# A change to a kernel

A Trainium2 kernel in raw Bass. Each change is traced through the code before it is run; then its result is given, and at the end why.

## The inputs

From the reference program:

~~~python
D_MODEL = 2048
BATCH = 1
SEQ = 2048
DEPTH = 1
CHUNK = 64
MEM_TOKENS = 256
MIX_WIDTH = D_MODEL
A_HEAD_DIM = 64
A_WIDTH = MIX_WIDTH // 2
A_HEADS = A_WIDTH // A_HEAD_DIM
A_KV_HEADS = max(1, A_HEADS // 8)
A_GROUP = A_HEADS // A_KV_HEADS
A_KV_WIDTH = A_KV_HEADS * A_HEAD_DIM
WINDOW = 128
WINDOW_CHUNKS = WINDOW // CHUNK
A_KEYS = WINDOW_CHUNKS * CHUNK
CONV_WIDTH = MIX_WIDTH // 4
CONV_TAPS = 3
MEM_HEADS = 4
MEM_WIDTH = MIX_WIDTH - A_WIDTH - CONV_WIDTH
MEM_HEAD_DIM = MEM_WIDTH // MEM_HEADS
N_BUCKETS = 32
MAX_DISTANCE = WINDOW
EPS = 1e-6
SPLIT_SIZES = (A_WIDTH, A_KV_WIDTH, A_KV_WIDTH, A_WIDTH,
               CONV_WIDTH, CONV_WIDTH, CONV_WIDTH, CONV_WIDTH,
               MEM_WIDTH, MEM_WIDTH)
IN_WIDTH = sum(SPLIT_SIZES)
kernel_name = "hymba_style_swa_sink_shortconv_memxattn_layer"
_drawn_inputs = setup_inputs
def setup_inputs(seed: int = 0) -> dict:
    key = jax.random.key(seed)
    ks = jax.random.split(key, 16)
    f32 = jnp.float32
    x = jax.random.normal(ks[0], (BATCH, SEQ, D_MODEL), f32)
    mem = jax.random.normal(ks[1], (BATCH, MEM_TOKENS, D_MODEL), f32)
    ln_gain = 1.0 + 0.02 * jax.random.normal(ks[2], (DEPTH, D_MODEL), f32)
    w_in = jax.random.normal(ks[3], (DEPTH, D_MODEL, IN_WIDTH), f32) * D_MODEL ** -0.5
    q_norm_a = 1.0 + 0.02 * jax.random.normal(ks[4], (DEPTH, A_HEAD_DIM), f32)
    k_norm_a = 1.0 + 0.02 * jax.random.normal(ks[5], (DEPTH, A_HEAD_DIM), f32)
    sinks = 0.5 * jax.random.normal(ks[6], (DEPTH, A_HEADS), f32)
    conv_w = jax.random.normal(ks[7], (DEPTH, CONV_TAPS, CONV_WIDTH), f32) * CONV_TAPS ** -0.5
    mem_ln_gain = 1.0 + 0.02 * jax.random.normal(ks[8], (DEPTH, D_MODEL), f32)
    w_mem_kv = jax.random.normal(ks[9], (DEPTH, D_MODEL, 2 * MEM_WIDTH), f32) * D_MODEL ** -0.5
    q_norm_m = 1.0 + 0.02 * jax.random.normal(ks[10], (DEPTH, MEM_HEAD_DIM), f32)
    k_norm_m = 1.0 + 0.02 * jax.random.normal(ks[11], (DEPTH, MEM_HEAD_DIM), f32)
    w_out = jax.random.normal(ks[12], (DEPTH, MIX_WIDTH, D_MODEL), f32) * MIX_WIDTH ** -0.5
    rel_bias = 0.5 * jax.random.normal(ks[13], (N_BUCKETS, A_HEADS), f32)
    return {"x": x, "mem": mem, "ln_gain": ln_gain, "w_in": w_in,
            "q_norm_a": q_norm_a, "k_norm_a": k_norm_a, "sinks": sinks, "conv_w": conv_w,
            "mem_ln_gain": mem_ln_gain, "w_mem_kv": w_mem_kv, "q_norm_m": q_norm_m,
            "k_norm_m": k_norm_m, "w_out": w_out, "rel_bias": rel_bias}
def setup_inputs(seed=0):
    import zlib
    import numpy as np
    out = dict(_drawn_inputs(seed))
    spreads = {}
    factors = {'ln_gain': 4.698,
     'q_norm_a': 57.51,
     'k_norm_a': 49.679,
     'sinks': 8.0,
     'mem_ln_gain': 41.3,
     'q_norm_m': 40.006,
     'k_norm_m': 40.375,
     'rel_bias': 8.0}
    for name, (base, spread) in spreads.items():
        noise = np.random.default_rng([zlib.crc32(name.encode()), seed]).standard_normal(out[name].shape)
        drawn = base * np.exp(spread * noise) if base else spread * noise
        out[name] = __import__('jax').numpy.asarray(drawn.astype(out[name].dtype))
    for name, factor in factors.items():
        out[name] = (out[name] * factor).astype(out[name].dtype)
    return out
~~~

## The kernel

This version passes the check below. Parts that the changes do not touch are left out, as marked.

~~~python
import itertools
import math
from contextlib import ExitStack
import numpy as np
import concourse.bass as bass
from concourse import mybir
F32 = mybir.dt.float32
F32R = mybir.dt.float32r
ALU = mybir.AluOpType
ACT = mybir.ActivationFunctionType
AX = mybir.AxisListType
P = 128
D = 2048
SEQ = 2048
MEM = 256
A_HEAD, A_KV = 64, 2
CHUNK = 64
KEYS = 2 * CHUNK
# ... lines 19 to 22 left out
TOK = 512
GROUPS = SEQ // TOK
KT = D // P
TT = TOK // P
CHUNKS = TOK // CHUNK
SLOT = 1024
HALF = SLOT // 2
KV_SLOTS, SB_SLOTS = 4, 8
Q_A, KV_A, G_A, B_C, C_C, X_C, G_C, Q_M, G_M = 0, 1024, 1280, 2304, 2816, 3328, 3840, 4352, 4864
TOKEN_BLOCKS = ("KV", "QA0", "QA1", "QM")
BLOCKS = ["KV", "QA0", "QA1", "QM", "C", "X", "B"]
# ... lines 34 to 37 left out
USES = len(BLOCKS)
MEM_USES = 2
MEM_DONE = 2
DONE = 3 * USES
# ... lines 42 to 53 left out
UNIT_AT = {17 + 2 * c: ("A", 0, c) for c in range(8)}
UNIT_AT.update({33 + 2 * c: ("A", 1, c) for c in range(8)})
UNIT_AT.update({34 + 2 * n: ("M", n // 2, n % 2) for n in range(8)})
UNIT_SLOTS = sorted(UNIT_AT)
UNIT = [UNIT_AT[s] for s in UNIT_SLOTS]
UNITS = len(UNIT)
LOCAL = [8 * a + c if kind == "A" else None for kind, a, c in UNIT]
LOCAL_UNITS = 2 * CHUNKS
LAST_LOCAL = max(u for u in range(UNITS) if UNIT[u][0] == "A")
FIRST_OF = {0: 0, 1: UNIT.index(("A", 1, 0)), 2: UNIT.index(("M", 0, 0))}
SCORES_AT = {s: u for u, s in enumerate(UNIT_SLOTS)}
MOVE_POS = {GROUP_SLOTS * g + s + 6: (g, u) for g in range(GROUPS) for s, u in SCORES_AT.items()}
# ... lines 66 to 71 stand in the diff
_s = 0
for _j, _b in enumerate(BLOCKS):
    _s += KV_SLOTS if _b == "KV" else SB_SLOTS
    LAST_SLOT[_s - 1] = (_j, _b)
# ... lines 76 to 86 left out
REL = KEYS + CHUNK - 1
ROW = REL + 1
PRODUCTS = (("A11", "B11"), ("S2", "T2"), ("A12", "B21"), ("S3", "T3"), ("S1", "T1"), ("A22", "T4"),
# ... lines 90 to 92 left out
HALF_K = KT // 2
PRODUCT_SLOTS = 4
PAIR_SLOTS = len(PRODUCTS) * PRODUCT_SLOTS
# ... lines 96 to 107 stand in the diff
X_RSQRT_AT = {4: 0, 7: 1, 10: 2, 13: 3}
X_SCALE_AT = {5: 0, 8: 1, 10: 2, 14: 3}
# ... lines 110 to 118 left out
LAST_LOAD_POS = {51: ("low", 0), 53: ("top", 1), 55: ("low", 2), 57: ("low", 1), 58: ("low", 3)}
HALF_LOAD_AT = {(0, 6): 0, (0, 12): 5, (0, 15): 4, (0, 18): 1, (0, 22): 2, (0, 26): 7, (1, 2): 6,
# ... lines 121 to 131 stand in the diff
def bucket_one_hot():
    rel = np.arange(REL) - (KEYS - 1)
# ... lines 134 to 140 left out
def program(nc, x, mem, ln_gain, w_in, q_norm_a, k_norm_a, sinks, conv_w, mem_ln_gain, w_mem_kv,
# ... lines 142 to 146 left out
    with ctx:
        def sb(name, shape, dt=F32):
            return ctx.enter_context(nc.sbuf_tensor(name, shape, dt))
        def bank(name, shape):
            return ctx.enter_context(nc.psum_tensor(name, shape, F32))
        def sem(name):
            return ctx.enter_context(nc.semaphore(name))
# ... lines 154 to 156 left out
        ungated = nc.alloc_sbuf_tensor_at("ungated", [P, KT, TOK], F32, offset=mix_at)
        early = nc.alloc_sbuf_tensor_at("early", [P, KT, TOK], F32, offset=mix_at + KT * TOK * 4)
# ... lines 159 to 200 left out
        vecs = sb("vecs", [P, VECS])
        mem_gain, gain = vecs[:, MEM_GAIN:MEM_GAIN + KT], vecs[:, GAIN:GAIN + KT]
# ... lines 203 to 209 stand in the diff
        neg_sink = sb("neg_sink", [P, 8])
        prev_mask = sb("prev_mask", [P, 1])
# ... lines 212 to 216 left out
        k_mean = sb("k_mean", [P, 8])
        k_scale = sb("k_scale", [P, 8])
# ... lines 219 to 237 stand in the diff
        vecs_ready = sem("vecs_ready")
        c_dma = sem("c_dma")
        c_pool = sem("c_pool")
        c_dve = sem("c_dve")
# ... lines 242 to 249 left out
        dense_done = sem("dense_done")
        bank_free = [sem(f"bank_free{b}") for b in range(4)]
# ... lines 252 to 280 left out
        q_squared = sem("q_squared")
# ... lines 282 to 285 left out
        biased = sem("biased")
# ... lines 287 to 290 left out
        exped = sem("exped")
        denom_ready = sem("denom_ready")
        inverted = sem("inverted")
        probs_ready = sem("probs_ready")
        turned = sem("turned")
        moved = [sem(f"moved{i}") for i in range(2)]
        probs_t_ready = sem("probs_t_ready")
        valued = sem("valued")
# ... lines 299 to 304 stand in the diff
        half_in = [sem(f"half_in{n}") for n in range(8)]
        x_gained = sem("x_gained")
# ... lines 307 to 318 left out
        sums_read = sem("sums_read")
        stage_in = sem("stage_in")
        resid_added = sem("resid_added")
        stored = {c: sem(f"stored_{c}") for c in ("c11", "c12", "c21", "c22")}
        block = ctx.enter_context(nc.Block())
        OUT_DONE = GROUPS * 3 * USES + MEM_DONE
        def product_stands(eng, r, i, t):
# ... lines 326 to 328 left out
            else:
                eng.wait_ge(half_used, 2 * (OUT_BASE + PRODUCT_SLOTS * (n + 1)))
# ... lines 331 to 334 left out
        def gating(r):
            return r % 4 < 2
# ... lines 337 to 371 left out
        def reads_of(r):
            return sum(READS_A_PAIR - 4 * gating(n) for n in range(r))
        def reads_in(r, i):
            return 4 * (i - (gating(r) and i > 2))
# ... lines 376 to 379 left out
        def sums_to(j):
            per_pair = 2 * PRODUCT_SLOTS * 3
            r, at = j // PAIR_SLOTS, j % PAIR_SLOTS
            done = sum(2 for a in range(at + 1) if PRODUCTS[a // PRODUCT_SLOTS][0] in ("S3", "S1", "S4"))
            return per_pair * r + done
# ... lines 385 to 387 left out
        def sums_stand(eng, done, b, slots):
            if b < 3:
# ... lines 390 to 396 stand in the diff
        def q_blocks(kind):
            return slice(12, 16) if kind == 2 else slice(4 * kind, 4 * kind + 4)
        def flat(rows, kind):
            return rows[:, q_blocks(kind), :].rearrange("p b t -> p (b t)")
        def mem_query(i, head):
            return flat(early, 2).rearrange("p (i h x) -> p i h x", i=4, h=M_HEADS)[:, i, head, :]
        def a_query(a, c, p):
            rows = slice(64 * (p // 2), 64 * (p // 2) + 64)
            return flat(early, a).rearrange("p (i t x) -> p i t x", i=4, t=TT)[
# ... lines 406 to 412 left out
        def regions_scored(eng, g, kq):
            if kq == 0:
                eng.wait_ge(scored, g * UNITS + 8)
            elif kq == 1:
                eng.wait_ge(scored, g * UNITS + LAST_LOCAL + 1)
            elif kq == 2:
                eng.wait_ge(conv_step, (g + 1) * CONV_STEPS)
            else:
                eng.wait_ge(scored, g * UNITS + UNITS)
# ... lines 422 to 428 left out
        def top_load(eng, kq):
            eng.wait_ge(h_stored, 16 * TT * GROUPS)
# ... lines 431 to 451 left out
        def _(sp):
            def weights(slot_mod, count, first, src):
                if not first:
                    sp.wait_ge(lo_ready, 2 * (count - 3))
                sp.dma_start(raw[:, slot_mod, :].rearrange("p (j c) -> p j c", c=src.shape[1]),
# ... lines 457 to 462 stand in the diff
            def store_queries(g, kind):
                sp.wait_ge(q_turned, g * 3 + kind + 1)
                sp.wait_ge(q_in[kind], 16 * g)
                sp.dma_start(q_rows[kind].rearrange("i (c j) x -> (i c) (j x)", j=4),
                             flat(ungated, kind)).then_inc(q_out[kind], 16)
            def load_queries(g, kind):
                sp.wait_ge(q_out[kind], 16 * (g + 1))
                sp.dma_start(flat(early, kind).rearrange("p (i x) -> p i x", i=4),
# ... lines 471 to 474 left out
            def vec(row, n, src):
                sp.dma_start(vec_rows[row:row + n, :], src).then_inc(vecs_in, 16)
# ... lines 477 to 482 left out
            for i, src in enumerate((q_norm_a, k_norm_a)):
                sp.dma_start(vec_rows[NORMS + i:NORMS + i + 1, :].rearrange("o (h d) -> o h d", h=2),
                             src.unsqueeze(1).broadcast_to([1, 2, A_HEAD])).then_inc(vecs_in, 16)
# ... lines 486 to 491 left out
            sp.dma_start(rel_tab[:, :], rel_bias).then_inc(c_dma, 16)
            sp.dma_start(sink[:, :], sinks).then_inc(c_dma, 16)
            sp.dma_start(gain_of[:, :], gain_rows).then_inc(c_dma, 16)
            for s in range(4, MEM_SLOTS):
                if s in FIRST_X_LOAD_AT:
                    tile = FIRST_X_LOAD_AT[s]
                    sp.dma_start(first_rows(2 + tile), rows_in(x, tile)).then_inc(first_in[tile], 16)
                if s == BIAS_IN_AT:
                    sp.wait_ge(bias_out, 16)
# ... lines 501 to 560 left out
        def _(pool):
# ... lines 562 to 587 left out
            def t_sum(g, n, first):
                done = 4 * (SB_SLOTS * g + n)
# ... lines 590 to 630 left out
            def add_resid(r, to, t, made, loaded):
                pool.wait_ge(sums_read, reads_of(r) + made)
                pool.wait_ge(stage_in, 64 * nth_pair(r) + loaded)
                nc.gpsimd.tensor_tensor(to[:, t, :], to[:, t, :], stage[:, t, :],
                                        ALU.add).then_inc(resid_added, 1)
            def mix(r, block, first, end):
                quarter, rows = gated_rows(r, block)
                gates = {"c11": stage, "c22": u3, "c21": p1, "c12": u2}[block]
                if first == 0:
                    pool.wait_ge(half_in[quarter + 4 * (block[1] == "2")], 16 * (r // 4) + 16)
                for t in range(first, end):
                    pool.wait_ge(silu_ready, 16 * nth_pair(r) + MIXED_COUNT[block] + t + 1)
                    to = rows[:, 4 * quarter + t, :]
                    nc.gpsimd.tensor_tensor(to, gates[:, t, :], to, ALU.mult).then_inc(mixed, 1)
            for j in range(OUT_SLOTS):
                if j + 2 < OUT_SLOTS:
# ... lines 647 to 653 stand in the diff
                    continue
                if at in (9, 10):
# ... lines 656 to 664 left out
        def _(act):
# ... lines 666 to 672 left out
            for b in (2, 3):
                act.sem_inc(bank_free[b], MEM_USES)
# ... lines 675 to 682 left out
            def x_load(g, n):
# ... lines 684 to 688 left out
                if n == 1:
                    act.wait_ge(rows_stored, 64 * g)
# ... lines 691 to 709 left out
            def x_scale_of(g, n):
                act.wait_ge(x_rstd, 2 + TT + g * TT + n + 1)
                act.wait_ge(x_squares, 2 + TT + g * TT + n + 1)
                nc.scalar.activation(x_bufs[n % 2], x_bufs[n % 2], ACT.Copy,
                                     scale=x_scale[:, 0:1]).then_inc(x_scaled, 1)
# ... lines 715 to 753 left out
            def rows_store(g, quarter):
                if quarter == 2:
                    for b in range(4):
                        act.wait_ge(bank_free[b], (g + 1) * USES + MEM_USES)
                else:
                    act.wait_ge(o_ready, g * UNITS + {0: 8, 1: LAST_LOCAL + 1, 3: UNITS}[quarter] + 1)
                act.dma_start(half_rows[4 * quarter:4 * quarter + 4, :, TOK * g:TOK * g + TOK]
                              .rearrange("b p t -> p b t"),
                              ungated[:, 4 * quarter:4 * quarter + 4, :]).then_inc(rows_stored, 16)
# ... lines 763 to 777 left out
            def values_kv(g, slots):
                act.wait_ge(valued, g * UNITS + 1)
# ... lines 780 to 790 left out
            def evacuate(j, name, g, slots):
                done = g * DONE + MEM_DONE + 3 * j
                if name == "KV":
                    values_kv(g, slots)
                elif name in TOKEN_BLOCKS:
                    rows = early[:, q_blocks(j - 1), :]
                    if name == "QM":
                        act.wait_ge(h_stored, 16 * TT * (g + 1))
                    for t in range(4):
# ... lines 800 to 816 stand in the diff
                    nc.scalar.activation(ungated[:, 8 + b, :], early[:, 8 + b, :], ACT.Copy,
                                         scale=taps[:, 2, b:b + 1]).then_inc(conv_first, 1)
            def softmax_exp(g, u):
                U = g * UNITS + u
                if UNIT[u][0] == "M":
                    act.wait_ge(shifted, U + 1)
                    act.wait_ge(turned, U + 1)
                    for h in range(2):
                        e = nc.scalar.activation(probs[:, u % 2, 256 * h:256 * h + 256],
                                                 ps_t[:, 256 * h:256 * h + 256], ACT.Exp,
                                                 bias=shift[:, h:h + 1],
# ... lines 828 to 834 stand in the diff
                                                 accum_out=total[:, p:p + 1])
                e.then_inc(exped, 1)
            def probs_high(g, u):
                U = g * UNITS + u
                act.wait_ge(moved[u % 2], g * 768 + (u // 2) * 64 + 64)
                if LOCAL[u]:
                    act.wait_ge(valued, g * UNITS + LOCAL.index(LOCAL[u] - 1) + 2)
                else:
                    act.wait_ge(valued, g * UNITS + 1)
                nc.scalar.activation(pt_hi[:, :], probs_t[:, u % 2, :, :].rearrange("p a q -> p (a q)"),
                                     ACT.Copy).then_inc(pt_high, 1)
            def attention_out(g, u):
                U = g * UNITS + u
                act.wait_ge(valued, U + 2)
# ... lines 849 to 871 left out
            for s in range(MEM_SLOTS):
                if s == SB_SLOTS - 1:
                    act.wait_ge(x_rstd, 2)
                    for m in range(2):
                        act.wait_ge(half_used, 2 * SB_SLOTS) if m else act.wait_ge(dense_done, 1)
                        nc.scalar.activation(stage[:, 2 + m, :], acc[m][:, :], ACT.Copy,
                                             scale=mem_scale[:, m:m + 1]).then_inc(bank_free[m], 1)
# ... lines 879 to 900 left out
            def a_high(j, h):
# ... lines 902 to 921 left out
                else:
                    act.wait_ge(t_stored, 16 * SB_SLOTS * GROUPS)
                if j in (2, 3):
                    act.wait_ge(o_ready, GROUPS * UNITS + 1)
                nc.scalar.activation(in_32s(a_parts(j, h)[0]), a_source(j, h),
                                     ACT.Copy).then_inc(a_hi_ready, 1)
            for g in range(GROUPS):
                base = g * GROUP_SLOTS + MEM_SLOTS
                last = g == GROUPS - 1
                for s in range(GROUP_SLOTS):
# ... lines 932 to 940 left out
                    if s in LAST_SLOT:
                        evacuate(*LAST_SLOT[s], g, base + s + 1)
# ... lines 943 to 952 stand in the diff
                        t_load(g, T_LOAD_AT[s])
# ... lines 954 to 964 left out
                    if not last and s in H_LOAD_AT:
# ... lines 966 to 973 stand in the diff
                gp = nth_pair(r)
                if block == "c11":
# ... lines 976 to 980 left out
                for t in range(TT):
# ... lines 982 to 985 left out
                    else:
                        i = {"c22": 4, "c21": 5, "c12": 6}[block]
                        act.wait_ge(sums_read, reads_of(r) + reads_in(r, i) - 4 + t + 1)
# ... lines 989 to 993 left out
            for j in range(OUT_SLOTS):
                r, at = j // PAIR_SLOTS, j % PAIR_SLOTS
                n = nth_pair(r)
                if at == 1 and r and not gating(r - 1):
                    act.wait_ge(sums_read, reads_of(r))
                    act.dma_start(rows_of(out, r - 1, 0, 1), u2[:, :, :]).then_inc(stored["c12"], 16)
# ... lines 1000 to 1031 left out
                if at == 14:
                    act.wait_ge(sums_read, reads_of(r) + 8)
                    act.dma_start(rows_of(out, r, 0, 0), stage[:, :, :]).then_inc(stored["c11"], 16)
                if at == 16:
                    act.wait_ge(stored["c11"], 16 * n + 16)
                    act.dma_start(stage[:, :, :], rows_of(x, r, 1, 1)).then_inc(stage_in, 16)
                if at == 20:
                    act.wait_ge(resid_added, 12 * n + 8)
                    act.dma_start(stage[:, :, :], rows_of(x, r, 1, 0)).then_inc(stage_in, 16)
# ... lines 1041 to 1047 stand in the diff
                act.wait_ge(sums_read, reads_of(PAIRS) - TT + t + 1)
                rows, cols = out_block(PAIRS - 1, 0, 1)
                act.dma_start(out[rows, cols].rearrange("(t p) c -> t p c", p=P)[t], u2[:, t, :]
                              ).then_inc(stored["c12"], 16)
            for c in ("c11", "c21", "c22"):
                act.wait_ge(stored[c], 16 * PAIRS // 2)
            act.wait_ge(stored["c12"], 16 * (PAIRS // 2 - 1 + TT))
        @block.vector
        def _(dve):
            dve.sem_inc(x_flipped, 1)
            nc.vector.memset(keys[:, :, :], 0.0).then_inc(c_dve, 1)
            nc.vector.memset(v_carry[:, :], 0.0).then_inc(c_dve, 1)
            nc.vector.memset(carry[:, :, :], 0.0).then_inc(c_dve, 1)
            nc.vector.memset(prev_mask[:, :], MASKED).then_inc(unmasked, 1)
            dve.wait_ge(c_dve, 3)
            def first_mean(tile):
# ... lines 1064 to 1066 left out
                nc.vector.tensor_scalar(x_mean[:, 1:2], x_sq[:, 0:1], 1.0 / D, EPS,
                                        ALU.mult, ALU.add).then_inc(x_meaned, 1)
            def first_scale(tile):
                dve.wait_ge(x_rstd, tile + 1)
                rows = first_rows(tile)
                nc.vector.tensor_scalar(rows, rows, x_scale[:, 0:1], None,
                                        ALU.mult).then_inc(x_scaled, 1)
# ... lines 1074 to 1090 left out
            def x_mean_of(g, n):
                dve.wait_ge(x_squares, 2 + TT + g * TT + n + 1)
                nc.vector.tensor_scalar(x_mean[:, 1:2], x_sq[:, 0:1], 1.0 / D, EPS,
                                        ALU.mult, ALU.add).then_inc(x_meaned, 1)
# ... lines 1095 to 1155 left out
            def query_means(g, kind):
                n = QCOLS[kind]
                dve.wait_ge(q_squared, g * 3 + kind + 1)
                nc.vector.tensor_reduce(
                    q_sq[:, 0:n], ungated[:, q_blocks(kind), :].rearrange(
                        "p t (h d) -> p (t h) d", h=n // 4), AX.X, ALU.add).then_inc(q_summed, 1)
                dve.wait_ge(q_summed, g * 3 + kind + 1)
                nc.vector.tensor_scalar(q_mean[:, 0:n], q_sq[:, 0:n], n / 4 / 512, EPS,
                                        ALU.mult, ALU.add).then_inc(q_meaned, 1)
# ... lines 1165 to 1186 left out
            def probs_low(g, u):
                dve.wait_ge(pt_high, g * LOCAL_UNITS + LOCAL[u] + 1)
                nc.vector.tensor_tensor(pt_lo[:, :],
                                        probs_t[:, u % 2, :, :].rearrange("p a q -> p (a q)"),
                                        pt_hi[:, :].bitcast(F32), ALU.subtract).then_inc(probs_t_ready, 1)
            def attention_sum(g, u):
                dve.wait_ge(o_low, g * LOCAL_UNITS + LOCAL[u] + 1)
                a, c = UNIT[u][1:]
                hi = ps_o[0:64, :].rearrange("p (b h e q) -> p h b e q", b=4, h=2, e=2)
                for h in range(2):
                    o = ungated[64 * h:64 * h + 64, 4 * a:4 * a + 4, CHUNK * c:CHUNK * c + CHUNK
                                ].rearrange("p b (e q) -> p b e q", e=2)
# ... lines 1199 to 1204 stand in the diff
                    conv_block(g, CONV_UNIT[s])
            def softmax(g, u):
                U = g * UNITS + u
                kind, a, c = UNIT[u]
                dve.wait_ge(scored, U + 1)
                pb = probs[:, u % 2, :]
                if kind == "M":
                    n, w = 2, 256
                    nc.vector.tensor_reduce(shift[:, 0:2],
# ... lines 1214 to 1222 stand in the diff
                        last = nc.vector.tensor_tensor(
                            pb[:, 256 * half:256 * half + 256], pair_bank(2 * half)[:, 0:256],
                            bias[:, 4 * a + 2 * half:4 * a + 2 * half + 2, :].rearrange(
                                "p b k -> p (b k)"), ALU.add)
                    last.then_inc(biased, 1)
                    dve.wait_ge(biased, A + 1)
                    if c == 0:
                        dve.wait_ge(unmasked, min(g, 1) + 1)
                        prev = pb.rearrange("p (b k) -> p b k", b=4)[:, :, 0:CHUNK]
# ... lines 1232 to 1259 stand in the diff
                    ).then_inc(turned, 1)
            def conv_block(g, b):
                u, y = early[:, 8 + b, :], ungated[:, 8 + b, :]
                done = g * CONV_STEPS + 2 * b
                def link(ins, n):
                    ins.then_inc(conv_step, 1)
                    dve.wait_ge(conv_step, done + n)
                dve.wait_ge(conv_first, 4 * g + b + 1)
                link(nc.vector.scalar_tensor_tensor(
                    out=y[:, 1:], in0=u[:, 0:TOK - 1], scalar=taps[:, 1, b:b + 1], in1=y[:, 1:],
                    op0=ALU.mult, op1=ALU.add), 1)
# ... lines 1271 to 1290 stand in the diff
                    values_low(g, slots)
                elif name == "X":
                    dve.wait_ge(h_stored, 16 * TT * (g + 1))
                    for b in range(4):
                        dve.wait_ge(bank_free[b], g * USES + MEM_USES + j)
                        sums_stand(dve, done, b, slots)
                        nc.vector.tensor_tensor(early[:, 8 + b, :], acc[b][:, :],
                                                ungated[:, 8 + b, :], ALU.mult
                                                ).then_inc(bank_free[b], 1)
                elif name == "B":
                    for b in range(4):
                        sums_stand(dve, done, b, slots)
                        y = ungated[:, 8 + b, :]
                        nc.vector.tensor_tensor(y, acc[b][:, :], y, ALU.mult).then_inc(bank_free[b], 1)
# ... lines 1305 to 1318 left out
            for i, width in enumerate((A_HEAD, M_HEAD)):
                nc.vector.scalar_tensor_tensor(
                    out=key_gain[:, i:i + 1], in0=norm_in[:, 2 * i:2 * i + 1],
                    scalar=width ** -0.5, in1=norm_in[:, 2 * i + 1:2 * i + 2],
                    op0=ALU.mult, op1=ALU.mult).then_inc(c_dve, 1)
            dve.wait_ge(c_dve, 5)
            def mem_raw():
                for m in range(2):
                    dve.wait_ge(bank_free[m], 1)
# ... lines 1328 to 1338 left out
            for half in range(2):
                dve.wait_ge(k_turned, half + 1)
                nc.vector.tensor_scalar(mem_k[:, :, P * half:P * half + P],
                                        (ps_o if half == 0 else ps_z)[:, :].rearrange(
                                            "p (h k) -> p h k", h=4),
                                        key_gain[:, 1:2], None, ALU.mult).then_inc(mem_ready, 1)
            for k in range(FIRST_TURNS[K_TURN_MEM][-1] + 1, KT):
                first_low(k)
# ... lines 1347 to 1353 stand in the diff
                name, k = PRODUCTS[i][0], 2 * s + h
                s2 = a_tile(r, "low", k)
                if name == "S3":
                    ins = (a_tile(r, "low", HALF_K + k), s2, ALU.subtract)
                elif name == "S1":
                    ins = (a_tile(r, "top", k), s2, ALU.add)
                elif name == "S4":
                    if gating(r):
# ... lines 1362 to 1364 left out
                    ins = (a_tile(r, "top", HALF_K + k), s2, ALU.subtract)
# ... lines 1366 to 1369 left out
                nc.vector.tensor_tensor(in_32s(s_sum[:, h, :]), *ins).then_inc(s_made, 1)
# ... lines 1371 to 1375 left out
            def s2_tiles(r, n):
                k0 = 2 * k_order(r, 1)[n]
                if gating(r):
                    for kq in (k0 // 4, 2 + k0 // 4):
                        dve.wait_ge(low_in[kq], 16 * (r // 4) + 16)
                    dve.wait_ge(top_in[k0 // 4], 16 * (r // 4) + 16)
                else:
                    dve.wait_ge(mixed, 32 * (r // 4) + (24 if k0 >= 4 else 28))
                for k in (k0, k0 + 1):
                    low = a_tile(r, "low", k)
                    nc.vector.tensor_tensor(low, low, a_tile(r, "top", k),
                                            ALU.subtract).then_inc(s2_step, 1)
                for k in (k0, k0 + 1):
                    low = a_tile(r, "low", k)
                    dve.wait_ge(s2_step, 16 * (r // 2) + 4 * n + (k - k0) + 1)
                    nc.vector.tensor_tensor(low, low, a_tile(r, "low", HALF_K + k),
                                            ALU.add).then_inc(s2_step, 1)
            def combine(r, i):
                out_to, addend = {1: (u2, p1), 2: (stage, stage), 3: (u3, p1), 4: (u3, u3), 5: (p1, p1),
                                  6: (u2, u2)}[i]
                if i == 1:
                    dve.wait_ge(p1_kept, 4 * r + 4)
# ... lines 1398 to 1403 stand in the diff
                    elif i == 4:
                        dve.wait_ge(resid_added, 12 * nth_pair(r) + 8)
                    elif i == 5:
                        dve.wait_ge(resid_added, 12 * nth_pair(r) + 12)
                for t in range(TT):
                    product_stands(dve, r, i, t)
                    nc.vector.tensor_tensor(out_to[:, t, :], product_banks(r, i)[t][:, :],
                                            addend[:, t, :], ALU.add).then_inc(sums_read, 1)
            for g in range(GROUPS):
                base = g * GROUP_SLOTS + MEM_SLOTS
                last = g == GROUPS - 1
                for s in range(GROUP_SLOTS):
# ... lines 1416 to 1418 left out
                    if s in LAST_SLOT:
                        evacuate(*LAST_SLOT[s], g, base + s + 1)
                    if s == KV_SLOTS:
                        def kv_raw():
                            dve.wait_ge(v_hi, g * 4 + 4)
                        key_means(stage[:, 2, :], stage[:, 3, :], A_HEAD, g + 2, kv_raw)
# ... lines 1425 to 1433 stand in the diff
                        turn_probs(g, SCORES_AT[s])
# ... lines 1435 to 1452 left out
            for j in range(OUT_SLOTS):
                r, at = j // PAIR_SLOTS, j % PAIR_SLOTS
                if at in COMBINE_AT and (j or at):
                    i = COMBINE_AT[at]
                    if i != 2 or not gating(r):
                        combine(r - (i == 6), i)
                if j + 2 < OUT_SLOTS:
                    for h in range(2):
# ... lines 1461 to 1468 stand in the diff
            pe.sem_inc(turned, 2)
            pe.sem_inc(valued, 1)
# ... lines 1471 to 1482 left out
            def feature_slot(s, par, count, uses):
                edge_slot = s == 0 or s == SB_SLOTS - 1
                pe.wait_ge(lo_ready, 2 * count + (2 if edge_slot else 1))
                for h, kk, b in in_order(1, 4, edge_slot):
                    if s == 0 and h == 0:
                        pe.wait_ge(bank_free[b], uses)
# ... lines 1489 to 1498 left out
            def token_slot(s, slots, par, count, uses, hi, lo, tiles):
# ... lines 1500 to 1504 left out
                for h, kk, t in in_order(inner, tiles, edge_slot):
                    if s == 0 and uses is not None and h == kk == 0:
                        pe.wait_ge(bank_free[t], uses)
# ... lines 1508 to 1549 left out
            def before_product(r, i, t):
                if i == 2:
                    pe.wait_ge(p1_kept, 4 * r + t + 1)
                elif i > 2:
                    if i == 4 and gating(r):
                        pe.wait_ge(silu_ready, 16 * nth_pair(r) + t + 1)
                    else:
                        pe.wait_ge(sums_read, reads_of(r) + (reads_in(r, i - 2) - 4) + t + 1)
                elif r:
# ... lines 1559 to 1565 stand in the diff
                    pe.wait_ge(bank_free[t], GROUPS * USES + MEM_USES)
            def mem_turn(quad):
# ... lines 1568 to 1582 left out
            def scores(g, u):
                U = g * UNITS + u
                kind, a, c = UNIT[u]
                which = 2 if kind == "M" else a
                if u == FIRST_OF[which]:
                    pe.wait_ge(q_in[which], 16 * (g + 1))
                    if which == 0:
                        pe.wait_ge(k_ready, g * 2 + 2)
# ... lines 1591 to 1606 stand in the diff
                                                a_query(a, c, p),
                                                keys[rows, a, CHUNK * c:CHUNK * c + KEYS],
                                                start=True, stop=True)
                last.then_inc(scored, 1)
            def values(g, u):
                U = g * UNITS + u
                kind, a, c = UNIT[u]
                if kind == "M":
                    pe.wait_ge(moved[u % 2], g * 768 + (u // 2) * 64 + 64)
                else:
                    pe.wait_ge(probs_t_ready, g * LOCAL_UNITS + LOCAL[u] + 2)
# ... lines 1618 to 1627 left out
                else:
                    if LOCAL[u] == 0:
# ... lines 1630 to 1632 left out
                    last = nc.tensor.matmul(ps_o[:, :], v, pt_lo[:, :], start=False, stop=True)
                last.then_inc(valued, 1)
# ... lines 1635 to 1641 stand in the diff
                last.then_inc(k_turned, 1)
            for quad in range(4):
# ... lines 1644 to 1726 left out
~~~

## The check

Each version is built for the chip and then run in the instruction-level simulator with its race detector on. The run must end, and the outputs must be finite and agree with the reference within bounds. A version can fail by a data race, a semaphore race, a deadlock, NaN or inf, wrong values, a read of memory that it has not written, or a refusal by the build. The simulator fills memory that was never written with NaN and refuses most reads of bytes that still belong to an earlier tile.

## Change 1, to the kernel above

~~~diff
--- before.py
+++ after.py
@@ -66,6 +66,7 @@
 SPLIT_AT = {s + 2: u for s, u in SCORES_AT.items() if UNIT[u][0] == "A"}
 VALUES_AT = {s + 3: u for s, u in SCORES_AT.items()}
 CONV_FIRST_AT = 44
+EDGES_AT = 8
 CONV_UNIT = {45: 0, 47: 1}
 CONV_AT = {49: 2, 50: 3}
 LAST_SLOT = {}
@@ -96,12 +97,15 @@
 PAIRS = 8
 GATE_COLUMNS = ((G_A, G_A + 512), (G_C, G_M))
 OUT_SLOTS = PAIRS * PAIR_SLOTS
-COMBINE_AT = {8: 1, 13: 2, 16: 3, 20: 4, 24: 5, 0: 6}
+COMBINE_AT = {8: 1, 13: 2, 20: 4, 0: 6}
+COMBINE_LATE_AT = {17: 3, 25: 5}
 READS_A_PAIR = 4 * (len(PRODUCTS) - 1)
-SILU_AT = {12: "c11", 21: "c22", 25: "c21"}
+SILU_AT = {12: "c11", 21: "c22", 26: "c21"}
 MIX_AT = {13: ("c11", 0, 2), 14: ("c11", 2, 4), 21: ("c22", 0, 3), 22: ("c22", 3, 4),
-          26: ("c21", 0, 2), 27: ("c21", 2, 4)}
-LAST_SILU_AT, LAST_MIX_AT = 1, {2: (0, 2), 3: (2, 4)}
+          27: ("c21", 0, 2)}
+LAST_SILU_AT = 1
+LAST_MIX_AT = {0: ("c21", 2, 4), 2: ("c12", 0, 2), 3: ("c12", 2, 4)}
+S2_EARLY_AT = 27
 MIXED_COUNT = {"c11": 0, "c22": 4, "c21": 8, "c12": 12}
 X_LOAD_AT = {1: 0, 4: 1, 7: 2, 10: 3}
 X_SQUARE_AT = {3: 0, 6: 1, 9: 2, 12: 3}
@@ -121,11 +125,11 @@
                 (1, 6): 3}
 X_HALF_LOAD_AT = {(2, 4): 0, (2, 6): 1, (2, 8): 2, (2, 23): 3, (3, 4): 4, (3, 6): 5, (3, 8): 6,
                   (3, 23): 7}
-T_LOAD_AT = {7: 0, 11: 1, 16: 2, 21: 3, 27: 4, 33: 5, 38: 6, 43: 7}
-T_SUM_AT = {8: (0, 0), 9: (0, 2), 13: (1, 0), 14: (1, 2), 17: (2, 0), 18: (2, 2), 22: (3, 0), 23: (3, 2),
+T_LOAD_AT = {7: 0, 11: 1, 18: 2, 23: 3, 27: 4, 33: 5, 38: 6, 43: 7}
+T_SUM_AT = {8: (0, 0), 9: (0, 2), 15: (1, 0), 16: (1, 2), 20: (2, 0), 21: (2, 2), 24: (3, 0), 25: (3, 2),
             29: (4, 0), 30: (4, 2), 34: (5, 0), 35: (5, 2), 39: (6, 0), 40: (6, 2), 44: (7, 0),
             45: (7, 2)}
-T_STORE_AT = {10: 0, 15: 1, 19: 2, 25: 3, 31: 4, 36: 5, 41: 6, 47: 7}
+T_STORE_AT = {10: 0, 17: 1, 22: 2, 26: 3, 31: 4, 36: 5, 41: 6, 47: 7}
 ROWS_STORE_AT = {36: 0}
 ROWS_STORE_NEXT = {1: (1, 3, 2)}
 ROWS_STORE_LATE = {4: 1, 5: 3, 6: 2}
@@ -203,7 +207,8 @@
         taps = vecs[:, TAPS:TAPS + 12].rearrange("p (t b) -> p t b", t=3)
         norm_in = vecs[:, NORMS:NORMS + 4]
         carry = sb("carry", [P, 4, 2])
-        edge = sb("edge", [P, 3, 4])
+        edge = sb("edge", [P, 4, 2])
+        edge_of = sb("edge_of", [P, 4])
         gain_of = sb("gain_of", [P, 4 * KT])
         key_gain = sb("key_gain", [P, 2])
         sink = sb("sink", [P, 8])
@@ -219,19 +224,18 @@
         q_sq = sb("q_sq", [P, 32])
         q_mean = sb("q_mean", [P, 32])
         q_scale = sb("q_scale", [P, 32])
-        neg_max = sb("neg_max", [P, 4])
         shift = sb("shift", [P, 4])
         sink_in = sb("sink_in", [P, 4])
-        sink_exp = sb("sink_exp", [P, 4])
         total = sb("total", [P, 4])
         denom = sb("denom", [P, 4])
-        inverse = sb("inverse", [P, 4])
         rel_tab = sb("rel_tab", [BUCKETS, 16])
         acc = [bank(f"acc{b}", [P, 512]) for b in range(4)]
         ps_s = bank("ps_s", [P, 512])
         ps_t = bank("ps_t", [P, 512])
         ps_o = bank("ps_o", [P, 512])
         ps_z = bank("ps_z", [P, 512])
+        inverse, neg_max = ps_z[:, 256:260], ps_z[:, 260:264]
+        sink_exp, sink_p = ps_z[:, 264:268], ps_z[:, 268:276]
         mem_gain_in = sem("mem_gain_in")
         vecs_in = sem("vecs_in")
         vecs_turned = sem("vecs_turned")
@@ -299,6 +303,7 @@
         o_ready = sem("o_ready")
         conv_first = sem("conv_first")
         conv_step = sem("conv_step")
+        edge_step = sem("edge_step")
         silu_ready = sem("silu_ready")
         mixed = sem("mixed")
         rows_stored = sem("rows_stored")
@@ -390,7 +395,7 @@
                 eng.wait_ge(dense_done, done + b + 1)
             else:
                 eng.wait_ge(half_used, 2 * slots)
-        CONV_STEPS = 2 * 4 + 4
+        CONV_STEPS = 2 * 4 + 2
         PAIR_ORDER = (0, 2, 1, 3)
         def pair_bank(p):
             return ps_s if p < 2 else ps_z
@@ -457,6 +462,8 @@
                              src.rearrange("(j p) c -> p j c", p=P)).then_inc(raw_in[slot_mod], 16)
             def move_probs(g, u):
                 sp.wait_ge(turned, g * UNITS + u + 3)
+                if g or u >= 2:
+                    sp.wait_ge(valued, g * UNITS + u)
                 for i in range(4):
                     sp.dma_start(probs_t[:, u % 2, i, :], blocks_t[32 * i:32 * i + 32, u % 2, :, :]
                                  ).then_inc(moved[u % 2], 16)
@@ -647,7 +654,7 @@
                     low((j + 2) % 4, OUT_BASE + j + 2)
                 r, at = j // PAIR_SLOTS, j % PAIR_SLOTS
                 if r and gating(r - 1) and at in LAST_MIX_AT:
-                    mix(r - 1, "c12", *LAST_MIX_AT[at])
+                    mix(r - 1, *LAST_MIX_AT[at])
                 if gating(r):
                     if at in MIX_AT:
                         mix(r, *MIX_AT[at])
@@ -800,17 +807,19 @@
                         sums_stand(act, done, t, slots)
                         nc.scalar.activation(rows[:, t, :], acc[t][:, :],
                                              ACT.Copy).then_inc(bank_free[t], 1)
-                    for t in range(4):
-                        act.wait_ge(bank_free[t], g * USES + MEM_USES + j + 1)
-                    act.wait_ge(rows_stored, 64 * g)
-                    nc.scalar.activation(flat(ungated, j - 1), flat(early, j - 1),
-                                         ACT.Square).then_inc(q_squared, 1)
                 elif name == "C":
                     act.wait_ge(x_flipped, (g + 1) * TT + 1)
                     for b in range(4):
                         sums_stand(act, done, b, slots)
                         nc.scalar.activation(ungated[:, 8 + b, :], acc[b][:, :],
                                              ACT.Copy).then_inc(bank_free[b], 1)
+            def query_squares(j, name, g):
+                if name in TOKEN_BLOCKS and name != "KV":
+                    for t in range(4):
+                        act.wait_ge(bank_free[t], g * USES + MEM_USES + j + 1)
+                    act.wait_ge(rows_stored, 64 * g)
+                    nc.scalar.activation(flat(ungated, j - 1), flat(early, j - 1),
+                                         ACT.Square).then_inc(q_squared, 1)
             def conv_latest_tap(g):
                 for b in range(4):
                     act.wait_ge(bank_free[b], g * USES + MEM_USES + 6)
@@ -828,7 +837,7 @@
                                                  accum_out=total[:, h:h + 1])
                 else:
                     act.wait_ge(sink_ready, g * LOCAL_UNITS + LOCAL[u] + 1)
-                    nc.scalar.activation(sink_exp[:, :], sink_in[:, :], ACT.Exp)
+                    nc.scalar.activation(sink_exp, sink_in[:, :], ACT.Exp)
                     for p in range(4):
                         s = probs[:, u % 2, P * p:P * p + P]
                         e = nc.scalar.activation(s, s, ACT.Exp, bias=shift[:, p:p + 1],
@@ -943,10 +952,14 @@
                     if s == CONV_FIRST_AT:
                         conv_latest_tap(g)
                     high((s + 2) % 4, base + s + 2)
+                    if s in LAST_SLOT:
+                        query_squares(*LAST_SLOT[s], g)
                     if s in VALUES_AT:
                         attention_out(g, VALUES_AT[s])
                     if s in SPLIT_AT:
                         probs_high(g, SPLIT_AT[s])
+                    if s in X_SCALE_AT:
+                        x_scale_of(g, X_SCALE_AT[s])
                     if s in T_STORE_AT:
                         t_store(g, T_STORE_AT[s])
                     if s in T_LOAD_AT:
@@ -966,8 +979,6 @@
                         h_load(act, g, H_LOAD_AT[s])
                     if s in SCORES_AT:
                         softmax_exp(g, SCORES_AT[s])
-                    if s in X_SCALE_AT:
-                        x_scale_of(g, X_SCALE_AT[s])
                     if s in X_SQUARE_AT:
                         x_square(g, X_SQUARE_AT[s])
             def gate_silu(r, block):
@@ -1041,7 +1052,7 @@
                 if at == 21:
                     act.wait_ge(sums_read, reads_of(r) + 16)
                     act.dma_start(rows_of(out, r, 1, 1), u3[:, :, :]).then_inc(stored["c22"], 16)
-                if at == 25:
+                if at == 27:
                     act.wait_ge(sums_read, reads_of(r) + 20)
                     act.dma_start(rows_of(out, r, 1, 0), p1[:, :, :]).then_inc(stored["c21"], 16)
             for t in range(TT):
@@ -1199,6 +1210,8 @@
                     last = nc.vector.tensor_tensor(o, hi[:, h], o, ALU.add)
                 last.then_inc(o_ready, 1)
             def beside_exp(g, s):
+                if s in SPLIT_AT:
+                    probs_low(g, SPLIT_AT[s])
                 if s in Q_TURN_UNIT:
                     turn_queries(g, *Q_TURN_UNIT[s])
                 if s in CONV_UNIT:
@@ -1214,9 +1227,10 @@
                                             ps_t[:, :].rearrange("p (h k) -> p h k", h=2), AX.X,
                                             ALU.max, negate=True).then_inc(shifted, 1)
                     dve.wait_ge(exped, U + 2)
-                    nc.vector.reciprocal(inverse[:, 0:2], total[:, 0:2]).then_inc(inverted, 1)
+                    inv = ps_t[:, 0:2]
+                    nc.vector.reciprocal(inv, total[:, 0:2]).then_inc(inverted, 1)
                 else:
-                    n, w = 4, KEYS
+                    n, w, inv = 4, KEYS, inverse
                     A = g * LOCAL_UNITS + LOCAL[u]
                     dve.wait_ge(turned, U + 1)
                     for half in range(2):
@@ -1232,28 +1246,28 @@
                         nc.vector.tensor_scalar(prev, prev, prev_mask[:, 0:1], None,
                                                 ALU.add).then_inc(masked, 1)
                         dve.wait_ge(masked, g * 2 + a + 1)
-                    nc.vector.tensor_reduce(neg_max[:, :], pb.rearrange("p (b k) -> p b k", b=4),
+                    nc.vector.tensor_reduce(neg_max, pb.rearrange("p (b k) -> p b k", b=4),
                                             AX.X, ALU.max, negate=True).then_inc(maxed, 1)
                     dve.wait_ge(maxed, A + 1)
-                    nc.vector.tensor_tensor(shift[:, :], neg_max[:, :],
+                    nc.vector.tensor_tensor(shift[:, :], neg_max,
                                             neg_sink[:, 4 * a:4 * a + 4], ALU.min).then_inc(shifted, 1)
                     dve.wait_ge(shifted, U + 1)
-                    nc.vector.tensor_tensor(sink_in[:, :], sink[:, 4 * a:4 * a + 4], shift[:, :],
+                    nc.vector.tensor_tensor(sink_in[:, :], sink_p[:, 4 * a:4 * a + 4], shift[:, :],
                                             ALU.add).then_inc(sink_ready, 1)
                     beside_exp(g, UNIT_SLOTS[u])
                     dve.wait_ge(exped, U + 2)
-                    nc.vector.tensor_tensor(denom[:, :], total[:, :], sink_exp[:, :],
+                    nc.vector.tensor_tensor(denom[:, :], total[:, :], sink_exp,
                                             ALU.add).then_inc(denom_ready, 1)
                     dve.wait_ge(denom_ready, A + 1)
-                    nc.vector.reciprocal(inverse[:, :], denom[:, :]).then_inc(inverted, 1)
+                    nc.vector.reciprocal(inverse, denom[:, :]).then_inc(inverted, 1)
                 dve.wait_ge(inverted, U + 1)
                 pv = pb.rearrange("p (b k) -> p b k", b=n)
-                nc.vector.tensor_tensor(pv, pv, inverse[:, 0:n].unsqueeze(2).broadcast_to([P, n, w]),
+                nc.vector.tensor_tensor(pv, pv, inv.unsqueeze(2).broadcast_to([P, n, w]),
                                         ALU.mult).then_inc(probs_ready, 1)
             def turn_probs(g, u):
                 dve.wait_ge(probs_ready, g * UNITS + u + 1)
                 if g or u >= 2:
-                    dve.wait_ge(valued, g * UNITS + u)
+                    dve.wait_ge(moved[u % 2], g * 768 + (u // 2) * 64)
                 nc.vector.transpose(
                     blocks_t[:, u % 2, :, :].rearrange("p j (b a) -> p j b a", b=4),
                     probs[:, u % 2, :].rearrange("p (b c j) -> p j b c", b=4, j=4)
@@ -1271,20 +1285,23 @@
                 link(nc.vector.scalar_tensor_tensor(
                     out=y[:, 2:], in0=u[:, 0:TOK - 2], scalar=taps[:, 0, b:b + 1], in1=y[:, 2:],
                     op0=ALU.mult, op1=ALU.add), 2)
+            def edge_products(g):
+                dve.wait_ge(conv_step, g * CONV_STEPS)
+                nc.vector.tensor_tensor(edge[:, :, 1], taps[:, 0, :], carry[:, :, 1],
+                                        ALU.mult).then_inc(edge_step, 1)
+                nc.vector.tensor_tensor(edge[:, :, 0], taps[:, 1, :], carry[:, :, 1],
+                                        ALU.mult).then_inc(edge_step, 1)
+                nc.vector.tensor_tensor(edge_of[:, :], taps[:, 0, :], carry[:, :, 0],
+                                        ALU.mult).then_inc(edge_step, 1)
+                dve.wait_ge(edge_step, 4 * g + 3)
+                nc.vector.tensor_tensor(edge[:, :, 0], edge[:, :, 0], edge_of[:, :],
+                                        ALU.add).then_inc(edge_step, 1)
             def conv_edges(g):
-                y = ungated[:, 8:12, :]
-                done = g * CONV_STEPS + 8
-                def link(ins, n):
-                    ins.then_inc(conv_step, 1)
-                    dve.wait_ge(conv_step, done + n)
-                nc.vector.tensor_tensor(edge[:, 0, :], taps[:, 1, :], carry[:, :, 1], ALU.mult)
-                nc.vector.tensor_tensor(edge[:, 1, :], taps[:, 0, :], carry[:, :, 0], ALU.mult)
-                link(nc.vector.tensor_tensor(edge[:, 2, :], taps[:, 0, :], carry[:, :, 1],
-                                             ALU.mult), 1)
-                nc.vector.tensor_tensor(y[:, :, 1], y[:, :, 1], edge[:, 2, :], ALU.add)
-                link(nc.vector.tensor_tensor(y[:, :, 0], y[:, :, 0], edge[:, 0, :], ALU.add), 2)
-                link(nc.vector.tensor_tensor(y[:, :, 0], y[:, :, 0], edge[:, 1, :], ALU.add), 3)
-                link(nc.vector.tensor_copy(carry[:, :, :], early[:, 8:12, TOK - 2:TOK]), 4)
+                y = ungated[:, 8:12, 0:2]
+                dve.wait_ge(edge_step, 4 * g + 4)
+                nc.vector.tensor_tensor(y, y, edge[:, :, :], ALU.add).then_inc(conv_step, 1)
+                nc.vector.tensor_copy(carry[:, :, :], early[:, 8:12, TOK - 2:TOK]).then_inc(conv_step, 1)
+                dve.wait_ge(conv_step, (g + 1) * CONV_STEPS)
             def evacuate(j, name, g, slots):
                 done = g * DONE + MEM_DONE + 3 * j
                 if name == "KV":
@@ -1347,7 +1364,8 @@
             dve.wait_ge(c_dma, 64)
             nc.vector.tensor_scalar(neg_sink[:, :], sink[:, :], -1.0, None,
                                     ALU.mult).then_inc(c_dve, 1)
-            dve.wait_ge(c_dve, 6)
+            nc.vector.tensor_copy(sink_p, sink[:, :]).then_inc(c_dve, 1)
+            dve.wait_ge(c_dve, 7)
             dve.wait_ge(bias_in, 16 * BIAS_LOADS)
             def a_sum(j, h):
                 r, i, s = j // PAIR_SLOTS, j % PAIR_SLOTS // PRODUCT_SLOTS, j % PRODUCT_SLOTS
@@ -1398,6 +1416,8 @@
                     buffer_free(dve, r, "c12")
                 elif i == 3:
                     buffer_free(dve, r, "c22")
+                elif i == 4 and gating(r):
+                    dve.wait_ge(sums_read, reads_of(r) + reads_in(r, 3))
                 elif not gating(r):
                     if i == 2:
                         dve.wait_ge(stage_in, 64 * nth_pair(r) + 32)
@@ -1425,9 +1445,11 @@
                         key_scale(stage[:, 2, :], 8, A_HEAD, g + 2)
                     if s == K_TURN_SLOT:
                         keys_in(g)
+                    if s == EDGES_AT:
+                        edge_products(g)
                     if s in VALUES_AT and UNIT[VALUES_AT[s]][0] == "A":
                         attention_sum(g, VALUES_AT[s])
-                    if s in SPLIT_AT:
+                    if s in SPLIT_AT and s not in SCORES_AT:
                         probs_low(g, SPLIT_AT[s])
                     if s in SCORES_AT:
                         softmax(g, SCORES_AT[s])
@@ -1461,8 +1483,12 @@
                         a_sum(j + 2, h)
                     for h in range(2):
                         a_low(j + 2, h)
-                if r % 2 == 0 and 1 <= at <= PRODUCT_SLOTS:
+                if at in COMBINE_LATE_AT:
+                    combine(r, COMBINE_LATE_AT[at])
+                if r % 2 == 0 and (2 - gating(r)) <= at <= PRODUCT_SLOTS:
                     s2_tiles(r, at - 1)
+                if r % 4 == 1 and at == S2_EARLY_AT:
+                    s2_tiles(r + 1, 0)
             combine(PAIRS - 1, 6)
         @block.tensor
         def _(pe):
@@ -1559,7 +1585,7 @@
                     pe.wait_ge(sums_read, reads_of(r - 1) + reads_in(r - 1, 5 + i) - 4 + t + 1)
                 elif i == 0:
                     if t < 3:
-                        pe.wait_ge(exped, GROUPS * UNITS + 1)
+                        pe.wait_ge(probs_ready, GROUPS * UNITS)
                     else:
                         pe.wait_ge(o_ready, GROUPS * UNITS + 1)
                 else:
@@ -1591,16 +1617,20 @@
                     if which == 2:
                         pe.wait_ge(mem_ready, 2)
                 if kind == "M":
-                    if (a, c) == (0, 0):
-                        pe.wait_ge(exped, g * UNITS + 1)
-                    else:
-                        pe.wait_ge(exped, g * UNITS + UNIT.index(("M", (2 * a + c - 1) // 2, 1 - c)) + 2)
+                    if (a, c) != (0, 0):
+                        pe.wait_ge(probs_ready,
+                                   g * UNITS + UNIT.index(("M", (2 * a + c - 1) // 2, 1 - c)) + 1)
+                    elif g:
+                        pe.wait_ge(probs_ready, g * UNITS)
                     for h in range(2):
                         head = 2 * c + h
                         last = nc.tensor.matmul(ps_t[:, 256 * h:256 * h + 256], mem_query(a, head),
                                                 mem_k[:, head, :], start=True, stop=True)
                 else:
-                    pe.wait_ge(biased, g * LOCAL_UNITS + LOCAL[u])
+                    if LOCAL[u]:
+                        pe.wait_ge(probs_ready, g * UNITS + LOCAL.index(LOCAL[u] - 1) + 1)
+                    elif g:
+                        pe.wait_ge(probs_ready, (g - 1) * UNITS + LAST_LOCAL + 1)
                     for p in PAIR_ORDER:
                         rows = slice(64 * (p // 2), 64 * (p // 2) + 64)
                         last = nc.tensor.matmul(pair_bank(p)[:, P * (p % 2):P * (p % 2) + P],
@@ -1635,7 +1665,8 @@
             def turn_keys(g):
                 pe.wait_ge(k_normed, g + 2)
                 pe.wait_ge(x_free, 8 + KT)
-                pe.wait_ge(exped, g * UNITS + 1)
+                if g:
+                    pe.wait_ge(probs_ready, g * UNITS)
                 for t in range(TT):
                     last = nc.tensor.transpose(ps_t[:, P * t:P * t + P],
                                                stage[:, 2, P * t:P * t + P], ident[:, :])
~~~

### Trace

1. Inventory, in diff order.
 - Constants: `EDGES_AT`; `COMBINE_AT` split with `COMBINE_LATE_AT`; `SILU_AT`, `MIX_AT`, `LAST_MIX_AT`, `S2_EARLY_AT`; the `T_*_AT` tables.
 - Buffers: `edge` is reshaped and `edge_of` added. `inverse`, `neg_max`, `sink_exp` and new `sink_p` lie in `ps_z` columns 256:276. Semaphore `edge_step` is new and `CONV_STEPS` becomes 10.
 - SP: `move_probs` gains a `valued` wait. Pool: generic last mix.
 - ACT: `query_squares` follows `high`; `sink_exp` is in PSUM; `x_scale_of` is earlier; the c21 store goes 25 to 27.
 - DVE: `probs_low` enters `beside_exp`; M uses `ps_t[:, 0:2]`; `turn_probs` waits `moved`; edges are rewritten; `c_dve` reaches 7; combine 4 gains a wait; `s2_tiles` moves.
 - PE: score, key-turn and first-product waits move to `probs_ready`.

2. Operand legality. `neg_max` (PSUM) with `neg_sink` (SBUF), `sink_p` with `shift`, `total` with `sink_exp`, and `pv` with `inv` each have one PSUM tensor input. The Trainium skill's PSUM page allows VectorE one PSUM input and requires 4-byte writes; all are F32. ACT may write PSUM. The operands are legal.

3. Does the score matmul erase the small columns? Local scores write `ps_z` columns 0:256 with `start=True`. The PSUM page says the first matmul clears bits over the bank, not data. Columns 256:276 keep their bytes, and DVE/ACT read data without regard to those bits. `sink_p` is written after DVE has read all of `ps_z` for `mem_k`, and after the remaining `first_low` calls. DVE then waits `c_dve` 7 = 3 memsets + 2 gains + `neg_sink` + the copy. No printed later user before the output phase covers columns 268:276; the memory and values bodies are partly left out.

4. Do engines collide in bank `ps_z`? Unit u: PE scores, DVE adds bias, writes `neg_max`, reads `sink_p`; `sink_ready` releases ACT's `sink_exp`. DVE then runs `beside_exp`, whose printed parts are in SBUF, and waits `exped` U+2 before reading `sink_exp`. PE's next local score waits `LOCAL.index(LOCAL[u] - 1) + 1`. For slot 19 that is `probs_ready` 1; for slot 35 (local 9) it follows unit index 8 and asks for 9. The first local of group 1 asks for `LAST_LOCAL + 1`. The multiply reading `inverse` posts `probs_ready`, so PE enters only afterwards.

5. `ps_t`: the M reciprocal writes columns 0:2 after `exped`, so ACT has read them. For n = 2a+c the next M score waits for the preceding M unit's `probs_ready`. M(0,0) and `turn_keys` in g>0 wait for `g * UNITS`. In g=0 the removed value was `exped` 1, where the unit formula U+2 implies one initial count, so it protected no unit. The first output products wait `probs_ready` 96, or `o_ready` for t=3. The bank uses are ordered.

6. Does `probs_low` lose calls? SPLIT slots are 19, 21, ..., 49. SCORES slots contain odd 17..47, all type A, and even 34..48, type M. The A branch calls `beside_exp`; the M branch need not. Slot 49 is absent from SCORES and is handled by the loop. Every local gets one call.

7. Could that placement deadlock? At slot 21 DVE posts `sink_ready`, then waits `pt_high` for the unit of slot 19. ACT calls `probs_high` before `softmax_exp` at 21, needing that unit's move. DVE turned it at slot 19. The new SP wait for slot 19 (u=1, g=0) is skipped; for slot 21 (u=2), `valued` 2 means unit 0 valued at slot 20, with `valued` starting at 1. In the dense part, slot 40's move waits for slot 38's values at 41; SP reaches it at position 46, with preceding weight loads issued. Slot 38's own move precedes it. No cycle appears.

8. Buffer reuse. `valued >= U` means units through U-2 are valued, which frees `probs_t[u % 2]`, including the ACT and DVE reads behind those values. `turn_probs` waits all earlier moves of its parity: unit 2 needs 64, unit 23 needs 704, group 1 unit 0 needs 768. Each move posts four times 16, and a later same-parity move cannot start before this turn. Full DMA counts are used, so no partial completion satisfies the wait.

9. Conv edges. `edge[:, :, 0]` is tap1·carry1 + tap0·carry0; `edge[:, :, 1]` is tap0·carry1, the removed arithmetic. Three products reach `4g+3` before the add, and `conv_edges` waits `4g+4`. Blocks post 8 and the tail 2, matching 10: group 0 ends at 10, group 3 at 40. `carry` is replaced only after the products have completed.

10. ACT moves. `query_squares` keeps its bank and row-store waits and excludes KV. Slot 10 has both rsqrt and scale for tile 2. Could the earlier scale precede its producer on ACT? The body serving `X_RSQRT_AT` is left out, so this stays an unprinted risk. T rows stay load, sum, sum, store: 11/15/16/17, 18/20/21/22, 23/24/25/26; next load 27.

11. Output combines. With 28 slots, products 3 and 5 finish at slots 15 and 23, and their combines run at 17 and 25. The order remains 3, 4, 5. Product 5 at slot 20 needs combine 3. In gating pairs `reads_in(r, 3)` is 8, reached by combines 1 and 3, so the new combine-4 wait is satisfiable. Silu c21 at 26 follows combine 5, and the non-gating store at 27 keeps count 20.

12. Mixes. Calls give c11 4, c22 4, c21 2+2, c12 2+2 in unchanged order; the last three land at slots 0, 2, 3. `p1` stays live longer; the guard before its next copy is left out, while the ACT silu and `mixed` count orders remain.

13. Early S2. Pair 1 slot 27 runs `s2_tiles(2, 0)`, later slots 2..4 run n=1..3; pairs 0 and 4 run all four. `mixed` 24 covers k0>=4; k0<4 needs 28, from Pool slot 0 of pair 2. `k_order` is left out. With k0=4 the tiles are quarter 1 and low quarter 3, both mixed by 24. Product 0 of pair 2 reads only A11, so the in-place low writes hurt no printed reader. `s2_step` order stays n=0,1,2,3.

14. Weighing. The riskiest new access is ACT's `sink_exp` write into `ps_z` beside PE scores; `probs_ready` of the preceding local closes it. Leftover doubt lies in the rsqrt position, `k_order` and the guard on `p1`, none decided by printed lines. A pass is the forecast.

Verdict before the run: it passes the check (chance of passing: 77 in 100).

### Result

The version passed the check. It also gave the right result on a Trainium2 chip.

## Why change 1 passed

A near version failed with a data race:

~~~text
RaceCondition: Single-core race (core 0)
READ(u3_55) without proper synchronization with prior op WRITE(u3_55) which is DVE instruction #1414, but this READ is only synchronized with DVE instructions through #1413.
Prior Instruction I-12852 : DVE TensorTensor wait:S[dense_done]>=96 out=[dt.float32@u3_55_set:[[2048, 128], [1, 512]]] in=[dt.float32@acc0_set:[[512, 128], [1, 512]], dt.float32@xt_set:[[2048, 128], [1, 512]]] op=AluOpType.add  update:S[sums_read]++1
[cut]
~~~

From that version to this one:

~~~diff
--- before.py
+++ after.py
@@ -1417,4 +1417,6 @@
                 elif i == 3:
                     buffer_free(dve, r, "c22")
+                elif i == 4 and gating(r):
+                    dve.wait_ge(sums_read, reads_of(r) + reads_in(r, 3))
                 elif not gating(r):
                     if i == 2:
~~~

The easiest break is `combine(r, 4)` in a gating pair. Its entry `4: (u3, u3)` reads and rewrites the `u3` that `3: (u3, p1)` wrote. The change moves combine 3 from slot 16 to `COMBINE_LATE_AT` slot 17, behind that slot's sums, and combine 4 stays at slot 20.

The product wait does not cover this. For `i == 4 and gating(r)` PE waits `silu_ready`, not combine 3's `sums_read`, and on DVE the late combine 3 stands behind the last `a_low` that product 4 uses, so product 4 standing does not cover combine 3's write of `u3`.

The added `dve.wait_ge(sums_read, reads_of(r) + reads_in(r, 3))` closes it. `reads_in(r, 3)` is 8: four reads from combine 1 and four from combine 3, since combine 2 is skipped there.

Without those lines the run reported a read of `u3_55` unsynchronised with a DVE add of `acc0` and `xt` that updates `sums_read`. That fits combine 3, t=0, in pair 0; the reader is cut and is likely combine 4's first add. The message demands this order even though the likely reader is on the same engine. The Trainium skill's VectorE page says likewise that the DRAIN does not make a same-engine read-after-write safe.

Before the change, combine 3 stood ahead of slot 16's sums. Which wait ordered it there is not printed.

The trace in hindsight. The forecast was right. Step 11 decided this place: it counted `reads_in(r, 3)` as 8 from combines 1 and 3, but closed only that the wait is "satisfiable", without asking what it protects: the `u3` read after the late combine 3. Step 14 named the `sink_exp` write as riskiest, while the near version failed at `u3`. The result settles, for this run, the doubts over the X rsqrt position, `k_order` in the early `s2_tiles`, and the longer life of `p1`. Steps 10, 12 and 13 rested partly on left-out lines, as each or the last step says.

To carry over. When a DVE step that updates a buffer in place is kept while its DVE producer moves later, check that a counted wait covers the producer's write. A wait on the matmul product alone does not cover it when none of PE's own waits covers that producer.
